# A change to a kernel

A Trainium2 kernel in raw Bass. Each change is traced through the code before it is run; then its result is given, and at the end why.

## The inputs

From the reference program:

~~~python
D_MODEL = 1024
BATCH = 1
SEQ = 512
DEPTH = 2
GRID_W = 64
CTX_LEN = 256
EPS = 1e-6
NEG_INF = -1e30
MIX_WIDTH = D_MODEL
A_GROUPS = 4
A_CHUNK = 128
A_WIDTH = MIX_WIDTH // 2
A_GDIM = A_WIDTH // A_GROUPS
B_HEADS = 8
B_WIDTH = MIX_WIDTH - A_WIDTH
B_HDIM = B_WIDTH // B_HEADS
NA_ROWS = 8
NA_COLS = 16
NA_QCB = NA_COLS
NA_KCB = 2 * NA_COLS
C_HEADS = 16
C_KV_HEADS = 4
C_HDIM = D_MODEL // C_HEADS
C_QBLOCK = 128
ROPE_THETA = 10000.0
D_FF = 2816
CONV_W = 3
N_EVEN = (DEPTH + 1) // 2
N_ODD = DEPTH // 2
IN_AB = 2 * A_WIDTH + 3 * B_WIDTH
IN_C = (C_HEADS + 2 * C_KV_HEADS) * C_HDIM
HEAD_DIM = 64
MLA_HEADS = 6
MLA_NOPE = 64
MLA_ROPE = 32
MLA_V = 64
MLA_QK = MLA_NOPE + MLA_ROPE
Q_LORA = 256
KV_LORA = 128
SWA_HEADS = 6
SWA_KV_HEADS = 2
SWA_GROUP = SWA_HEADS // SWA_KV_HEADS
WINDOW = 128
SB_HEADS = 4
BLOCK = 128
NUM_BUCKETS = 32
MAX_DISTANCE = 128
MLA_WIDTH = MLA_HEADS * MLA_V
SWA_WIDTH = SWA_HEADS * HEAD_DIM
SB_WIDTH = SB_HEADS * HEAD_DIM
def setup_inputs(seed=0):
    out = dict(first_inputs(seed))
    for name, value in second_inputs(seed + 1).items():
        if name != "x":
            out[name + "_2"] = value
    return out
def setup_inputs(seed=0):
    import zlib
    import numpy as np
    out = dict(_drawn_inputs(seed))
    spreads = {}
    factors = {'a_b_s': 2.946,
     'a_v_g': 5.291,
     'b_rpb': 5.953,
     'c_q_g': 8.0,
     'c_k_g': 8.0,
     'conv_b': 5.393,
     'q_a_norm_2': 8.0,
     'mla_q_norm_2': 8.0,
     'mla_k_norm_2': 8.0,
     'swa_q_norm_2': 7.894,
     'swa_k_norm_2': 8.0,
     'sinks_2': 200.0,
     'rel_bias_2': 2.862}
    for name, (base, spread) in spreads.items():
        noise = np.random.default_rng([zlib.crc32(name.encode()), seed]).standard_normal(out[name].shape)
        drawn = base * np.exp(spread * noise) if base else spread * noise
        out[name] = __import__('jax').numpy.asarray(drawn.astype(out[name].dtype))
    for name, factor in factors.items():
        out[name] = (out[name] * factor).astype(out[name].dtype)
    return out
~~~

## The kernel

This version passes the check below. Parts that the changes do not touch are left out, as marked.

~~~python
from contextlib import ExitStack
import numpy as np
import concourse.bass as bass
from concourse import mybir
F32 = mybir.dt.float32
F32R = mybir.dt.float32r
I32 = mybir.dt.int32
ALU = mybir.AluOpType
ACT = mybir.ActivationFunctionType
AX_X = mybir.AxisListType.X
P = 128
D = 1024
KT = D // P
TX = 512
TC = 256
T0 = TX + TC
DFF = 2816
NF = DFF // P
GRP = NF // 2
BANK = 512
CH = 1024
RAW = 6
HL = 3
EPS = 1e-6
EARLY = 2
FIRST = 6
LOOPS = True
NEG = -1e30
GRID = 64
# ... lines 30 to 32 left out
COLS = {}
NCOL = 0
# ... lines 35 to 39 left out
def parts(T):
    return [(0, TX)] if T == TX else [(0, TX), (TX, TC)]
# ... lines 42 to 47 left out
        self.K, self.sem = K, K.sem
        self.base, self.c_next = dict(K.total), len(K.chunks)
        counts = self.counts()
        self.ring_before, K.ring_now = K.ring_now, None
# ... lines 52 to 56 left out
    def counts(self):
        return {}
    def at(self, name, n=0):
        return self.base.get(name, 0) + n
# ... lines 61 to 68 left out
    def slot(self, T, i, n=None):
        w = 1024 if T == T0 else 512
        s = i % self.ring(T)
        return self.K.pf[:, s * w:s * w + (T if n is None else n)]
# ... lines 73 to 90 left out
    def free(self, T, i):
        return self.sem[f"out_free{i % self.ring(T)}"]
    def is_read(self, T, i):
        return self.at(f"out_free{i % self.ring(T)}", i // self.ring(T) + 1)
# ... lines 95 to 98 left out
    def pe(self, e): pass
    def act(self, e): pass
    def dve(self, e): pass
    def pool(self, e): pass
def add_chunk(K, src, a, b, used):
    K.chunks.append((src, a, b, used))
def up_chunk(K, w, col, used, n=P):
# ... lines 106 to 108 left out
def load_chunk(K, sp, c, n=0, src=None):
    if c < K.loaded or c >= len(K.chunks):
        return
    K.loaded = c + 1
    own, a, b, _ = K.chunks[c]
# ... lines 114 to 118 left out
def split_hi(K, act, c, n=0):
    if c >= len(K.chunks):
        return
    _, a, b, _ = K.chunks[c]
    act.wait_ge(K.sem[f"raw_in{c % RAW}"], 16 * (c // RAW + 1) + n * (16 * LC // RAW))
    if c >= HL:
        act.wait_ge(K.sem["out_ready"], K.chunks[c - HL][3] + n * LT)
    act.activation(K.whi[:, c % HL, 0:a * b], K.raw[:, c % RAW, 0:a * b], ACT.Copy).then_inc(K.sem["w_hi"], 1)
def split_lo(K, pool, c, n=0):
    if c >= len(K.chunks):
        return
    _, a, b, _ = K.chunks[c]
# ... lines 131 to 133 left out
def chunk_ops(K, pe, c, n=0):
    pe.wait_ge(K.sem["w_lo"], c + 1 + n * LC)
    _, a, b, _ = K.chunks[c]
    return [w[:, c % HL, 0:a * b].rearrange("p (a b) -> p a b", a=a) for w in (K.whi, K.wlo)]
def three(pe, out, lhs, rhs, first, last):
    (lh, ll), (rh, rl) = lhs, rhs
    pe.matmul(out, lh, rh, start=first, stop=False)
    pe.matmul(out, lh, rl, start=False, stop=False)
    return pe.matmul(out, ll, rh, start=False, stop=last)
class Start(Phase):
    def counts(self):
        return {"const_in": 16 * (len(self.K.consts) + 2), "rpb_in": 16, "first_in": 32}
    def sp(self, e):
        K = self.K
        e.dma_start(K.cols[:, :], K.io["cols"]).then_inc(K.sem["first_in"], 16)
        e.dma_start(K.ones[:, :], K.io["ones"]).then_inc(K.sem["first_in"], 16)
    def act(self, e):
        K = self.K
# ... lines 152 to 157 left out
    def dve(self, e):
        e.wait_ge(self.K.sem["first_in"], 32)
    def pe(self, e):
        e.wait_ge(self.K.sem["first_in"], 32)
class SiluRows(Phase):
    def __init__(self, K, vectors, start=False):
        self.vectors, self.start = vectors, start
        super().__init__(K)
    def counts(self):
        return {"rows_in": 16 * len(self.vectors), "silu_ready": len(self.vectors)}
    def sp(self, e):
        K = self.K
# ... lines 170 to 174 left out
    def act(self, e):
        K = self.K
        self.settled(e)
        e.wait_ge(K.sem["rows_in"], self.at("rows_in", 16 * len(self.vectors)))
        for v in range(len(self.vectors)):
            e.activation(self.row(v), K.ada_acc[:, v, :], ACT.Silu).then_inc(self.sem["silu_ready"], 1)
# ... lines 181 to 184 left out
    def dve(self, e):
        e.wait_ge(self.sem["silu_ready"], self.at("silu_ready", len(self.vectors)))
# ... lines 187 to 189 left out
    def act(self, e):
        self.loaded(e)
        for c in range(HL):
            split_hi(self.K, e, c)
    def pool(self, e):
        self.loaded(e)
        for c in range(HL):
            split_lo(self.K, e, c)
    def dve(self, e):
        self.loaded(e)
        for name, n, scale in (("qg", 1, 0.125), ("swq", 2, 0.125), ("mq", 2, 96 ** -0.5)):
            gain = self.K.cols[:, COLS[name]:COLS[name] + n]
            ins = e.tensor_scalar(gain, gain, scale, None, ALU.mult)
        ins.then_inc(self.K.sem["dve_step"], 1)
        e.wait_ge(self.K.sem["dve_step"], self.K.step())
    def pe(self, e):
        self.loaded(e)
class Ada:
    def __init__(self, K, tasks):
        self.K, self.tasks, self.t0, self.rows = K, tasks, K.ada_tasks, K.rows
        K.ada_tasks += len(tasks)
    def place(self, c):
        K = self.K
# ... lines 213 to 216 left out
        K, t = self.K, self.t0 + i
# ... lines 218 to 221 left out
        dst, there, _ = self.place(c)
# ... lines 223 to 226 left out
        K, t = self.K, self.t0 + i
# ... lines 228 to 233 left out
            dve.wait_ge(K.sem["ada_read"], t + n * 2)
# ... lines 235 to 241 left out
        K, t = self.K, self.t0 + i
# ... lines 243 to 247 left out
        ins.then_inc(K.sem["ada_read"], 1)
class AdaOnly(Phase):
    def __init__(self, K, tasks):
        super().__init__(K)
        self.ada = Ada(K, tasks)
# ... lines 253 to 257 left out
    def dve(self, e):
        for i in range(len(self.ada.tasks)):
            for q in range(8):
                self.ada.acc(e, i, q)
            self.ada.finish(e, i)
def newton(ph, e, total, r, tmp, T, i, n=1):
    K = ph.K
    e.scalar_tensor_tensor(out=tmp, in0=total, scalar=n * EPS, in1=r, op0=ALU.add, op1=ALU.mult).then_inc(ph.free(T, i), 1)
    e.wait_ge(ph.free(T, i), ph.is_read(T, i))
    e.scalar_tensor_tensor(out=tmp, in0=tmp, scalar=-0.5 / n, in1=r, op0=ALU.mult, op1=ALU.mult).then_inc(K.sem["dve_step"], 1)
# ... lines 268 to 274 stand in the diff
        self.sums = self.norm_y + (pre is not None)
        super().__init__(K)
        self.y_read = K.y_read if post is not None else None
    def counts(self):
        c = self.ring_counts(self.T, self.sums)
        c.update(sq_ready=8 * self.sums, sq_used=7 * self.sums, r0_ready=self.sums)
# ... lines 281 to 287 left out
            act.wait_ge(self.sem["h_ready"], self.at("h_ready", k + 1))
    def squares(self, act, n, src, ready):
        K, T = self.K, self.T
        for k in range(8):
            ready(act, k)
            if k >= 2:
                act.wait_ge(self.sem["sq_used"], self.at("sq_used", 7 * n + k - 1))
            act.activation(K.t1[:, k % 2, 0:T], src[:, k, 0:T], ACT.Square).then_inc(self.sem["sq_ready"], 1)
        act.wait_ge(self.sem["out_ready"], self.at("out_ready", n + 1))
        act.activation(K.rstd[:, 0:T], self.slot(T, n), ACT.Abs_reciprocal_sqrt, bias=K.eps[:, 0:1]).then_inc(self.sem["r0_ready"], 1)
    def act(self, e):
        K, T = self.K, self.T
        if self.norm_y:
# ... lines 301 to 309 stand in the diff
            self.take(e, T, n)
            for k in range(8):
                e.wait_ge(self.sem["sq_ready"], self.at("sq_ready", 8 * n + k + 1))
# ... lines 313 to 315 left out
                ins.then_inc(self.sem["sq_used" if k < 7 else "out_ready"], 1)
    def rsqrt(self, e, n):
        e.wait_ge(self.sem["r0_ready"], self.at("r0_ready", n + 1))
        newton(self, e, self.slot(self.T, n), self.K.rstd[:, 0:self.T], self.K.t2[:, 1, 0:self.T], self.T, n)
    def dve(self, e):
        K, T = self.K, self.T
        for s, _ in enumerate(parts(T)):
            if self.post is not None:
                g, gate, factor = self.post[s]
                dst = K.coef[:, 16 * s:16 * s + 8]
                if g is not None:
                    ins = e.tensor_tensor(dst, K.mod[:, gate:gate + 8], K.cols[:, g:g + 8], ALU.mult)
                else:
                    ins = e.tensor_scalar(dst, K.mod[:, gate:gate + 8], factor, None, ALU.mult)
# ... lines 330 to 340 stand in the diff
            for k in range(8):
                src = K.y[:, k, 0:T]
                self.y_read(e, k)
                if self.norm_y:
                    e.tensor_tensor(K.t2[:, k % 2, 0:T], src, K.rstd[:, 0:T], ALU.mult).then_inc(K.sem["dve_step"], 1)
                    e.wait_ge(K.sem["dve_step"], K.step())
                    src = K.t2[:, k % 2, 0:T]
                for s, (a, w) in enumerate(parts(T)):
                    ins = e.scalar_tensor_tensor(out=K.h[:, k, a:a + w], in0=src[:, a:a + w],
                                                 scalar=K.coef[:, 16 * s + k:16 * s + k + 1],
                                                 in1=K.h[:, k, a:a + w], op0=ALU.mult, op1=ALU.add)
                ins.then_inc(self.sem["h_ready"], 1)
        if self.pre is not None:
# ... lines 354 to 380 stand in the diff
        for job in jobs:
            col, n, tok, _ = job
            own = tuple(range(c, c + (n // P if n > P else 1)))
# ... lines 384 to 387 left out
        self.c0 = len(K.chunks)
        for i, ((col, n, tok, _), t, own) in enumerate(self.products):
            if t:
                continue
            cols = list(range(col, col + n, P))
# ... lines 393 to 397 left out
    def counts(self):
        return self.ring_counts(self.T, len(self.products))
# ... lines 400 to 408 left out
    def two(self, w, own, k):
        s = [c % HL for c in own]
        if len(s) == 1:
            return w[:, s[0], k * P:(k + 1) * P].unsqueeze(1).to_broadcast([P, 2, P])
        step = abs(s[1] - s[0])
# ... lines 414 to 420 stand in the diff
                for k in range(8):
                    if i == 0 and self.x_wait:
                        self.x_wait(e, k)
# ... lines 424 to 426 left out
            else:
                e.wait_ge(K.sem["w_lo"], own[-1] + 1)
                for t in range(self.half):
                    out = self.slot(T, i)[:, t * 2 * P:(t + 1) * 2 * P].rearrange("p (j c) -> p j c", j=2)
                    for k in range(8):
                        if i == 0 and t == 0 and self.x_wait:
                            self.x_wait(e, k)
                        q = (tok + t) * P
# ... lines 435 to 444 stand in the diff
            else:
                e.wait_ge(self.sem["out_ready"], self.at("out_ready", i + 1))
                src = self.slot(T, i).rearrange("p (t c) -> p t c", t=self.half)[:, :, 0:n]
                read(e, src, tok).then_inc(self.free(T, i), 1)
                for c in own if tok else ():
                    split_hi(self.K, e, c + HL)
    def dve(self, e):
        for i in range(self.n):
            for g, q in self.rows_at(i):
# ... lines 454 to 464 stand in the diff
        self.c0 = len(K.chunks)
        out0 = self.base.get("out_ready", 0)
        for j in range(GRP + 1):
            if j < GRP:
                for q in range(4):
                    up_chunk(K, w_up, self.up_col(j, q), out0 + self.up_tile(j, q) + 1)
            if j > 0:
# ... lines 472 to 478 stand in the diff
                 act_lo=2 * GRP)
        return c
    def up_col(self, j, q):
        return (self.a_col, self.g_col)[q % 2] + (2 * j + q // 2) * P
    def up_chunk_of(self, j, q):
        return self.c0 + (q if j == 0 else 6 * j - 2 + q)
    def down_chunk_of(self, j, q):
        return self.c0 + 6 * j - 2 + (4 if j < GRP else 0) + q
    def up_tile(self, j, q):
        return q if j == 0 else 12 * j - 8 + q
    def down_tile(self, j, m):
        return 12 * j - 8 + (4 if j < GRP else 0) + m
    def free_n(self, n):
        return n * (LT // self.ring(self.T))
    def take_n(self, pe, i, n):
        if isinstance(n, int) and i < self.ring(self.T):
            self.take(pe, self.T, i)
        else:
            pe.wait_ge(self.sem[f"out_free{i % self.ring(self.T)}"], self.at(f"out_free{i % self.ring(self.T)}", i // self.ring(self.T) + self.free_n(n)))
    def run(self, e, body, mod=False):
        n2 = len([x for x in self.ada.tasks if len(x) == 2]) if mod else 0
        n1 = len(self.ada.tasks) - n2 if mod else 0
        first, end = 1, GRP
# ... lines 502 to 517 left out
    def sp(self, e):
        K = self.K
# ... lines 520 to 541 left out
        first = 1
        if LOOPS:
# ... lines 544 to 546 left out
            first = 2 * pairs + 1
            K.loaded += (pairs - 1) * LC
        for j in range(first, GRP):
            body(j, 0)
    def pe(self, e):
# ... lines 552 to 564 stand in the diff
                    ins.then_inc(self.sem["out_ready"], 1)
            if j > 0:
                e.wait_ge(self.sem["act_lo"], self.at("act_lo", 2 * j + n * 4))
                ws = [chunk_ops(K, e, self.down_chunk_of(j, q), n) for q in range(2)]
                b = (j - 1) % 2
                for m in range(8):
                    i = self.down_tile(j, m)
                    self.take_n(e, i, n)
                    for q, (wh, wl) in enumerate(ws):
                        for a, w in parts(T):
                            ins = three(e, self.slot(T, i)[:, a:a + w],
# ... lines 576 to 581 stand in the diff
        def body(e, j, n):
            for i in range(2) if j < GRP else ():
                for q in (2 * i, 2 * i + 1):
                    t = self.up_tile(j, q)
                    split_hi(K, e, self.up_chunk_of(j, q) + HL, n)
                    e.wait_ge(self.sem["out_ready"], self.at("out_ready", t + 1 + n * LT))
                    if j > 0:
                        e.wait_ge(self.sem["act_lo"], self.at("act_lo", 2 * (j - 1) + i + 1 + n * 4))
                    dst = (K.t1, K.t2)[q % 2][:, i, 0:T]
                    if self.conv is not None:
                        c = self.conv + 4 * (2 * j + i + (q % 2) * NF) + n * 16
                        e.activation(dst, self.slot(T, t), ACT.Identity, bias=K.cols[:, bass.ds(c + 3, 1)],
                                              scale=K.cols[:, bass.ds(c + 1, 1)]).then_inc(self.sem["tap"], 1)
                    elif q % 2:
                        e.activation(dst, self.slot(T, t), ACT.Silu).then_inc(self.sem["gate"], 1)
                if self.conv is not None:
                    e.wait_ge(self.free(T, t), self.is_read(T, t) + self.free_n(n))
                    e.activation(K.t2[:, i, 0:T], K.t2[:, i, 0:T], ACT.Silu).then_inc(self.sem["gate"], 1)
                e.wait_ge(self.sem["prod"], self.at("prod", 2 * j + i + 1 + n * 4))
                if j > 1:
                    e.wait_ge(self.sem["out_ready"], self.at("out_ready", self.down_tile(j - 1, 7) + 1 + n * LT))
# ... lines 603 to 609 stand in the diff
        def body(e, j, n):
            ada = self.ada if self.has_ada(j) else None
            for i in range(2) if j < GRP else ():
                for q in (2 * i, 2 * i + 1):
# ... lines 614 to 628 left out
                    elif q % 2:
                        e.wait_ge(self.sem["gate"], self.at("gate", 2 * j + i + 1 + n * 4))
                        e.tensor_tensor(K.t1[:, i, 0:T], self.slot(T, t - 1), K.t2[:, i, 0:T], ALU.mult).then_inc(self.sem["prod"], 1)
# ... lines 632 to 634 left out
                    for r in ((0, 1), (2, 3), (4,), (5,))[q] if ada else ():
                        ada.acc(e, j - 1, r, n)
# ... lines 637 to 644 stand in the diff
                if ada and m in (1, 4):
# ... lines 646 to 652 stand in the diff
        if self.conv is not None:
            K.steps += 4 * GRP
        self.run(e, body, True)
    def step_n(self, e, ins, j, q, n):
        ins.then_inc(self.K.sem["dve_step"], 1)
        e.wait_ge(self.K.sem["dve_step"], self.steps0 + 4 * j + q + 1 + n * 8)
    def pool(self, e):
        K, T = self.K, self.T
# ... lines 661 to 665 left out
                    e.wait_ge(self.sem["gate"], self.at("gate", 2 * j + i + 1 + n * 4))
# ... lines 667 to 669 left out
                                         K.ahi[:, j % 2, i, 0:T].bitcast(F32), ALU.subtract).then_inc(self.sem["act_lo"], 1)
# ... lines 671 to 675 left out
    def counts(self):
        c = self.ring_counts(T0, 4)
        c.update(var_ready=1, std_ready=1, v_ready=1)
        return c
    def dve(self, e):
        K = self.K
# ... lines 682 to 685 left out
        ins.then_inc(K.sem["dve_step"], 1)
        e.wait_ge(K.sem["dve_step"], K.step())
# ... lines 688 to 691 left out
        e.reciprocal(K.bag[:, :, 1], K.bag[:, :, 1]).then_inc(K.sem["dve_step"], 1)
        e.wait_ge(K.sem["dve_step"], K.step())
# ... lines 694 to 698 left out
            e.wait_ge(self.sem["out_ready"], self.at("out_ready", g + 1))
# ... lines 700 to 705 left out
    def act(self, e):
        K = self.K
        e.wait_ge(self.sem["var_ready"], self.at("var_ready", 1))
        e.activation(K.bag[:, :, 1], K.bag[:, :, 1], ACT.Sqrt, bias=K.eps[:, 0:1]).then_inc(self.sem["std_ready"], 1)
    def pe(self, e):
        K = self.K
# ... lines 712 to 717 left out
            ins.then_inc(self.sem["out_ready"], 1)
class Split(Phase):
    def __init__(self, K, srcs, T, ready, first=0):
        self.srcs, self.T, self.first, self.ready = srcs, T, first, ready
        super().__init__(K)
    def counts(self):
        return {"mix_hi": len(self.srcs), "mix_lo": len(self.srcs)}
    def act(self, e):
        K, T = self.K, self.T
        self.drained(e)
        e.wait_ge(self.sem[self.ready], self.at(self.ready))
        for i, src in enumerate(self.srcs):
            e.activation(K.xhi[:, self.first + i, 0:T], src, ACT.Copy).then_inc(self.sem["mix_hi"], 1)
    def pool(self, e):
        K, T = self.K, self.T
# ... lines 733 to 735 left out
                                     ALU.subtract).then_inc(self.sem["mix_lo"], 1)
class Heads:
    def __init__(self, heads, tiles, out, half=0, biased=False, diag=False, sinks=None):
        self.heads, self.tiles, self.out, self.half = heads, tiles, out, half
        self.biased, self.diag, self.sinks = biased, diag, sinks
class Bias:
    def __init__(self, n, raws, load, prepare, tile, free):
        self.n, self.raws, self.load, self.prepare, self.tile, self.free = n, raws, load, prepare, tile, free
class Attn(Phase):
    def __init__(self, K, groups, bias=None):
        self.groups, self.bias, self.pt_all = groups, bias, K.pt
# ... lines 747 to 754 left out
        self.ada_read = K.ada_tasks
# ... lines 756 to 798 left out
        K, bias = self.K, self.bias
# ... lines 800 to 802 left out
        e.wait_ge(K.sem["ada_read"], self.ada_read)
# ... lines 804 to 814 left out
        bias = self.bias
# ... lines 816 to 824 left out
        K, n = self.K, len(self.steps)
# ... lines 826 to 875 left out
        e.wait_ge(self.sem["mix_lo"], self.at("mix_lo"))
# ... lines 877 to 922 left out
        K, n = self.K, len(self.steps)
# ... lines 924 to 936 left out
                    e.tensor_reduce(m, x[:, w:], AX_X, ALU.max).then_inc(K.sem["dve_step"], 1)
                    e.wait_ge(K.sem["dve_step"], K.step())
                e.tensor_tensor_reduce(out=x[:, 0:w], in0=x[:, 0:w], in1=bias, scale=1.0, scalar=first, op0=ALU.add,
                                       op1=ALU.max, accum_out=m).then_inc(K.sem["dve_step"], 1)
                e.wait_ge(K.sem["dve_step"], K.step())
# ... lines 942 to 945 left out
                e.tensor_tensor(d, d, K.causal[:, :], ALU.add).then_inc(K.sem["dve_step"], 1)
                e.wait_ge(K.sem["dve_step"], K.step())
# ... lines 948 to 952 left out
                e.tensor_tensor(total, total, self.stat(3, s, j), ALU.add).then_inc(K.sem["dve_step"], 1)
                e.wait_ge(K.sem["dve_step"], K.step())
            e.reciprocal(r, total).then_inc(K.sem["dve_step"], 1)
            e.wait_ge(K.sem["dve_step"], K.step())
# ... lines 957 to 973 left out
class HeadNorm(Phase):
    def __init__(self, K, T, tiles, start=None, chunks=()):
        self.T, self.tiles, self.start = T, tiles, start
# ... lines 977 to 983 left out
        self.c0 = len(K.chunks)
        self.chunks = chunks
        for i, (w, col, n) in enumerate(chunks):
            up_chunk(K, w, col, self.base["out_ready"] + self.place["tile", i] + 1, n)
    def counts(self):
        c = self.ring_counts(self.T, len(self.order))
        n = len(self.tiles)
        c.update(sq_ready=n, r0_ready=n, qn_ready=n, qc_ready=sum(t["rope"] is not None for t in self.tiles))
        return c
# ... lines 993 to 995 left out
    def pe(self, e):
        K, T = self.K, self.T
# ... lines 998 to 1008 stand in the diff
                        for a, w in parts(T):
                            ins = three(e, out[:, a:a + w], (wh[:, k, :], wl[:, k, :]),
# ... lines 1011 to 1013 left out
            elif kind == "sum":
                e.wait_ge(self.sem["sq_ready"], self.at("sq_ready", j + 1))
                for a, w in parts(T):
                    ins = e.matmul(out[0:f, a:a + w], t["sum"], K.t1[0:f, j % 2, a:a + w], start=True, stop=True)
            else:
# ... lines 1019 to 1024 stand in the diff
        e.wait_ge(self.sem["out_ready"], self.at("out_ready"))
        def tile(j):
# ... lines 1027 to 1029 left out
            e.wait_ge(self.sem["out_ready"], self.at("out_ready", i + 1))
# ... lines 1031 to 1033 left out
        def guess(j):
            i, t = self.place["sum", j], self.tiles[j]
            f = t["dst"].shape[0]
            e.wait_ge(self.sem["out_ready"], self.at("out_ready", i + 1))
# ... lines 1038 to 1041 left out
            e.activation(self.rq(j, T)[0:f], self.slot(T, i)[0:f], ACT.Abs_reciprocal_sqrt,
                                  bias=K.eps[0:f, 0:1], scale=1.0 / t["n"]).then_inc(self.sem["r0_ready"], 1)
# ... lines 1044 to 1049 left out
        K, T = self.K, self.T
        e.wait_ge(self.sem["cs_ready"], self.at("cs_ready"))
        def norm(j):
            i, t = self.place["sum", j], self.tiles[j]
            f = t["dst"].shape[0]
            e.wait_ge(self.sem["r0_ready"], self.at("r0_ready", j + 1))
# ... lines 1056 to 1088 left out
    def __init__(self, K, groups):
        self.groups = groups
        super().__init__(K)
    def counts(self):
        c = self.ring_counts(TX, len(self.groups))
        c.update(sq_ready=sum(len(g[0]) for g in self.groups), sq_used=sum(len(g[0]) - 1 for g in self.groups),
                 r0_ready=len(self.groups), gn_ready=len(self.groups))
        return c
# ... lines 1097 to 1133 left out
    def __init__(self, K):
        self.pos, self.rtmp = K.pos_i, K.rtmp
        super().__init__(K)
    def counts(self):
        return {"ang_ready": 2, "cs_ready": 2}
# ... lines 1139 to 1174 left out
    def act(self, e):
        K = self.K
        e.wait_ge(self.sem["ang_ready"], self.at("ang_ready", 2))
        for t in (K.cosT, K.sinT):
            e.activation(t, t, ACT.Sin).then_inc(self.sem["cs_ready"], 1)
class BiasTable(Phase):
    def __init__(self, K, heads, tables):
        self.pos, self.heads, self.tables = K.pos_i, heads, tables
        super().__init__(K)
    def counts(self):
        return {"bias_ready": 1}
# ... lines 1186 to 1232 left out
    def __init__(self, K, heads, tables):
        self.heads, self.tables = heads, tables
        super().__init__(K)
    def counts(self):
        return {"bias_kept": 16 * len(self.heads)}
# ... lines 1238 to 1247 left out
    def __init__(self, K, heads):
        self.heads, self.pairs = heads, len(heads) // 2
        super().__init__(K)
    def counts(self):
        n, np_ = 8 * self.pairs, self.pairs
        return dict(z_ready=n, st_abs=2 * n, st_e=n, st_nl=n, a_ready=n, lg_ready=n, st_exp=n,
                    so_ready=np_, st_done=np_)
# ... lines 1255 to 1369 left out
    def __init__(self, K, uq, ukv):
        self.uq, self.ukv = uq, ukv
        super().__init__(K)
    def counts(self):
        return dict(self.ring_counts(TX, 4), mw_in=32)
# ... lines 1375 to 1389 left out
    def act(self, e):
        K = self.K
        for t in range(4):
            e.wait_ge(self.sem["out_ready"], self.at("out_ready", t + 1))
            e.activation(K.va[:, t, :], self.slot(TX, t)[:, 0:384], ACT.Copy).then_inc(self.free(TX, t), 1)
# ... lines 1395 to 1403 left out
def copy_to(dst, rows=slice(None), scale=1.0):
    return lambda e, src: e.activation(dst, src[rows], ACT.Copy, scale=scale)
# ... lines 1406 to 1408 left out
    def step(self):
        self.steps += 1
        return self.steps
def build(nc, io, out, stop=None):
# ... lines 1413 to 1417 left out
    with ExitStack() as ctx:
# ... lines 1419 to 1484 left out
        ng2 = lambda l, i: COLS["norm_g_2"] + 8 * (3 * l + i)
        def x_ready(ph, e, k):
            e.wait_ge(ph.sem["x_ready"], ph.at("x_ready", k - 7))
        def proj(T, w, jobs, wait=None, cls=Proj, **kw):
            ph = cls(K, T, w, jobs, **kw)
# ... lines 1490 to 1498 stand in the diff
        K.ada_first = at(0, FIRST * D).rearrange("p (a n) -> p a n", a=FIRST)
        AdaOnly(K, mods[0:EARLY])
# ... lines 1501 to 1511 left out
        jobs = [(1024 + g * P, P, False, copy_to(qT[:, g, :], scale=0.125)) for g in range(4)]
# ... lines 1513 to 1566 left out
        def tile1(dst, gain, rope, n=64, sums=None):
            return dict(dst=dst, gain=K.cols[0:dst.shape[0], gain:gain + 1], rope=rope, n=n,
                        sum=K.ones64[:, :] if sums is None else sums,
                        keep=lambda e, src, dst=dst: e.activation(dst, src, ACT.Copy))
# ... lines 1571 to 1577 stand in the diff
        K.pt = pt1
        Attn(K, [Heads([(pair(qT1, h, 0, TX), pair(kT1, QC[h] // 4, 0, T0), own(v1, QC[h] // 4, 64))
# ... lines 1580 to 1629 left out
            return lambda e, src: e.activation(dst, src[0:96], ACT.Copy)
        def keep_k(dst):
            def keep(e, src):
# ... lines 1633 to 1639 stand in the diff
            Rope2(K)
            jobs = [(g * P, P, False, copy_to(cq[:, g, :])) for g in range(2)]
            jobs += [(256, P, False, copy_to(K.ckv[:, 0, :])),
# ... lines 1643 to 1673 left out
                Attn(K, groups)
            c = COLS["out_norm"] + 8 * l
# ... lines 1676 to 1695 stand in the diff
        self.what, self.tasks = what, K.ada_tasks
        super().__init__(K)
    def counts(self):
        return {"table_in": 16 * len(self.what)}
# ... lines 1700 to 1709 left out
class U(Phase):
    def __init__(self, K, w):
        super().__init__(K)
        self.c0 = len(K.chunks)
        for g in range(4):
            up_chunk(K, w, g * P, self.base["out_ready"] + g + 1)
    def counts(self):
        c = self.ring_counts(T0, 4)
        c["ya_done"] = 4
        return c
# ... lines 1720 to 1740 left out
    def dve(self, e):
        K = self.K
        for g in range(4):
            e.wait_ge(self.free(T0, g), self.is_read(T0, g))
            e.tensor_tensor(K.sT[:, g, :], K.sT[:, g, :], K.t1[:, g % 2, :], ALU.mult).then_inc(self.sem["ya_done"], 1)
    def pool(self, e):
        for g in range(4):
# ... lines 1748 to 1760 stand in the diff
        @block.sync
        def _(sp):
# ... lines 1763 to 1765 left out
        def _(pe):
# ... lines 1767 to 1769 left out
        def _(act):
# ... lines 1771 to 1773 left out
        def _(dve):
# ... lines 1775 to 1777 left out
        def _(pool):
# ... lines 1779 to 1860 left out
~~~

## The check

Each version is built for the chip and then run in the instruction-level simulator with its race detector on. The run must end, and the outputs must be finite and agree with the reference within bounds. A version can fail by a data race, a semaphore race, a deadlock, NaN or inf, wrong values, a read of memory that it has not written, or a refusal by the build. The simulator fills memory that was never written with NaN and refuses most reads of bytes that still belong to an earlier tile. The race detector takes semaphore waits and drains, with what follows from them, as order. Queue order serves between TensorE's matmuls and transposes, except in the row-tile case below; on another engine it does not order a compute instruction's write after an earlier compute instruction's read, whatever the distance. It also counts as data races, when nothing orders them, two engines on one PSUM bank and 32-partition quadrant, reads included; two matmuls from different row tiles of one tiling mode into one bank and quadrant; and two Pool instructions in which different Q7 cores both read or both write the same 16 partitions, the cores being counted from each operand's start partition. A wait on an engine's compute instruction covers its earlier compute instructions. Most reads of SBUF or PSUM bytes last written under another tensor's name are refused, padding included.

## Change 1, to the kernel above

~~~diff
--- before.py
+++ after.py
@@ -268,7 +268,49 @@
     e.wait_ge(K.sem["dve_step"], K.step())
     e.scalar_tensor_tensor(out=r, in0=tmp, scalar=1.5, in1=r, op0=ALU.add, op1=ALU.mult).then_inc(K.sem["dve_step"], 1)
     e.wait_ge(K.sem["dve_step"], K.step())
-class Norm(Phase):
+class Modulated(Phase):
+    def product(self, k):
+        n = 2 if self.T == T0 else 3
+        a = k % n * self.T
+        return self.K.t2[:, :, :].rearrange("p a t -> p (a t)")[:, a:a + self.T]
+    def gains(self, e, s):
+        K = self.K
+        g, _, scale = self.pre[s]
+        e.scalar_tensor_tensor(
+            out=K.coef[:, 16 * s + 8:16 * s + 16], in0=K.mod[:, scale:scale + 8],
+            scalar=1.0, in1=K.cols[:, g:g + 8], op0=ALU.add, op1=ALU.mult).then_inc(K.sem["dve_step"], 1)
+        e.wait_ge(K.sem["dve_step"], K.step())
+    def high(self, e):
+        K = self.K
+        for k in range(8):
+            e.wait_ge(self.sem["xm_full"], self.at("xm_full", k + 1))
+            for s, (a, w) in enumerate(parts(self.T)):
+                shift = self.pre[s][1] + k
+                ins = e.activation(K.xhi[:, k, a:a + w], self.product(k)[:, a:a + w], ACT.Identity,
+                                   bias=K.mod[:, shift:shift + 1])
+            ins.then_inc(self.sem["xm_hi"], 1)
+    def low(self, e):
+        K, T = self.K, self.T
+        for i in range(9):
+            if i < 8:
+                n = 2 if T == T0 else 3
+                if i >= n:
+                    e.wait_ge(self.sem["x_ready"], self.at("x_ready", i - n + 1))
+                for s, (a, w) in enumerate(parts(T)):
+                    ins = e.scalar_tensor_tensor(out=self.product(i)[:, a:a + w], in0=K.h[:, i, a:a + w],
+                                                 scalar=K.coef[:, 16 * s + 8 + i:16 * s + 9 + i],
+                                                 in1=K.rstd[:, a:a + w], op0=ALU.mult, op1=ALU.mult)
+                ins.then_inc(self.sem["xm_full"], 1)
+            if i > 0:
+                k = i - 1
+                e.wait_ge(self.sem["xm_hi"], self.at("xm_hi", k + 1))
+                for s, (a, w) in enumerate(parts(T)):
+                    shift = self.pre[s][1] + k
+                    ins = e.scalar_tensor_tensor(out=K.xlo[:, k, a:a + w], in0=self.product(k)[:, a:a + w],
+                                                 scalar=K.mod[:, shift:shift + 1],
+                                                 in1=K.xhi[:, k, a:a + w].bitcast(F32), op0=ALU.add, op1=ALU.subtract)
+                ins.then_inc(self.sem["x_ready"], 1)
+class Norm(Modulated):
     def __init__(self, K, T, post, pre):
         self.T, self.post, self.pre = T, post, pre
         self.norm_y = post is not None and post[0][0] is not None
@@ -301,9 +343,7 @@
             self.squares(e, 0, K.y, self.y_read)
         if self.pre is not None:
             self.squares(e, self.sums - 1, K.h, self.h_there)
-            for k in range(8):
-                e.wait_ge(self.sem["xm_full"], self.at("xm_full", k + 1))
-                e.activation(K.xhi[:, k, 0:T], K.t2[:, k % 2, 0:T], ACT.Copy).then_inc(self.sem["xm_hi"], 1)
+            self.high(e)
     def pe(self, e):
         K, T = self.K, self.T
         for n in range(self.sums):
@@ -330,11 +370,7 @@
                 ins.then_inc(K.sem["dve_step"], 1)
                 e.wait_ge(K.sem["dve_step"], K.step())
             if self.pre is not None:
-                g, _, scale = self.pre[s]
-                e.scalar_tensor_tensor(
-                    out=K.coef[:, 16 * s + 8:16 * s + 16], in0=K.mod[:, scale:scale + 8],
-                    scalar=1.0, in1=K.cols[:, g:g + 8], op0=ALU.add, op1=ALU.mult).then_inc(K.sem["dve_step"], 1)
-                e.wait_ge(K.sem["dve_step"], K.step())
+                self.gains(e, s)
         if self.norm_y:
             self.rsqrt(e, 0)
         if self.post is not None:
@@ -354,27 +390,74 @@
             if self.post is not None:
                 e.wait_ge(self.sem["h_ready"], self.at("h_ready", 8))
             self.rsqrt(e, self.sums - 1)
-            for k in range(8):
-                if k >= 2:
-                    e.wait_ge(self.sem["x_ready"], self.at("x_ready", k - 1))
-                e.tensor_tensor(K.t2[:, k % 2, 0:T], K.h[:, k, 0:T], K.rstd[:, 0:T], ALU.mult).then_inc(K.sem["dve_step"], 1)
-                e.wait_ge(K.sem["dve_step"], K.step())
-                for s, (a, w) in enumerate(parts(T)):
-                    shift = self.pre[s][1] + k
-                    ins = e.tensor_scalar(K.t2[:, k % 2, a:a + w], K.t2[:, k % 2, a:a + w],
-                                          K.coef[:, 16 * s + 8 + k:16 * s + 9 + k], K.mod[:, shift:shift + 1],
-                                          ALU.mult, ALU.add)
-                ins.then_inc(self.sem["xm_full"], 1)
-    def pool(self, e):
-        K, T = self.K, self.T
-        if self.pre is not None:
-            for k in range(8):
-                e.wait_ge(self.sem["xm_hi"], self.at("xm_hi", k + 1))
-                e.tensor_tensor(K.xlo[:, k, 0:T], K.t2[:, k % 2, 0:T], K.xhi[:, k, 0:T].bitcast(F32),
-                                         ALU.subtract).then_inc(self.sem["x_ready"], 1)
+            self.low(e)
+class PreNorm(Modulated):
+    def __init__(self, K, pre):
+        self.T, self.pre = TX, [pre]
+        super().__init__(K)
+        self.h_done, self.ada_read, self.summed = K.h_done, K.ada_tasks, 0
+        self.split_after = {6: [], 8: []}
+        K.phases[-2].norm = self
+    def counts(self):
+        return dict(sq_ready=8, sq_used=8, r0_ready=1, xm_full=8, xm_hi=8, x_ready=8)
+    def total(self):
+        return self.K.pf[:, 6 * BANK:7 * BANK]
+    def square(self, k):
+        a = k % 3 * TX
+        return self.K.t1[:, :, :].rearrange("p a t -> p (a t)")[:, a:a + TX]
+    def sum(self, e, k):
+        if k < 0:
+            return
+        if k == 0:
+            e.wait_ge(self.sem["ada_read"], self.ada_read)
+        self.summed = k + 1
+        e.wait_ge(self.sem["sq_ready"], self.at("sq_ready", k + 1))
+        e.matmul(self.total(), self.K.mean_d[:, :], self.square(k), start=(k == 0),
+                 stop=(k == 7)).then_inc(self.sem["sq_used"], 1)
+    def pe(self, e):
+        for k in range(self.summed, 8):
+            self.sum(e, k)
+    def act(self, e):
+        K = self.K
+        e.preload_act_table_set("abs_reciprocal_sqrt_and_small")
+        e.wait_ge(self.sem["act_lo"], self.at("act_lo"))
+        for k in range(8):
+            self.h_done(e, k)
+            if k >= 3:
+                e.wait_ge(self.sem["sq_used"], self.at("sq_used", k - 2))
+            e.activation(self.square(k), K.h[:, k, 0:TX], ACT.Square).then_inc(self.sem["sq_ready"], 1)
+            for c in self.split_after[6] if k == 6 else ():
+                split_hi(K, e, c)
+        e.wait_ge(self.sem["sq_used"], self.at("sq_used", 8))
+        e.activation(K.rstd[:, 0:TX], self.total(), ACT.Abs_reciprocal_sqrt, bias=K.eps[:, 0:1]).then_inc(self.sem["r0_ready"], 1)
+        for c in self.split_after[8]:
+            split_hi(K, e, c)
+        self.high(e)
+    def dve(self, e):
+        K = self.K
+        self.gains(e, 0)
+        e.wait_ge(self.sem["r0_ready"], self.at("r0_ready", 1))
+        r, tmp = K.rstd[:, 0:TX], K.t2[:, 1, 0:TX]
+        e.scalar_tensor_tensor(out=tmp, in0=self.total(), scalar=EPS, in1=r, op0=ALU.add, op1=ALU.mult).then_inc(K.sem["dve_step"], 1)
+        e.wait_ge(K.sem["dve_step"], K.step())
+        e.scalar_tensor_tensor(out=tmp, in0=tmp, scalar=-0.5, in1=r, op0=ALU.mult, op1=ALU.mult).then_inc(K.sem["dve_step"], 1)
+        e.wait_ge(K.sem["dve_step"], K.step())
+        e.scalar_tensor_tensor(out=r, in0=tmp, scalar=1.5, in1=r, op0=ALU.add, op1=ALU.mult).then_inc(K.sem["dve_step"], 1)
+        e.wait_ge(K.sem["dve_step"], K.step())
+        self.low(e)
+class Gate:
+    def __init__(self, gate, factor):
+        self.gate, self.factor = gate, factor
+    def begin(self, K, e):
+        e.tensor_scalar(K.coef[:, 0:8], K.mod[:, self.gate:self.gate + 8], self.factor, None,
+                        ALU.mult).then_inc(K.sem["dve_step"], 1)
+        e.wait_ge(K.sem["dve_step"], K.step())
+    def add(self, K, e, m, product):
+        return e.scalar_tensor_tensor(out=K.h[:, m, 0:TX], in0=product, scalar=K.coef[:, m:m + 1],
+                                      in1=K.h[:, m, 0:TX], op0=ALU.mult, op1=ALU.add)
 class Proj(Phase):
-    def __init__(self, K, T, w, jobs, x_wait=None, tasks=()):
-        self.T, self.x_wait = T, x_wait
+    def __init__(self, K, T, w, jobs, x_wait=None, tasks=(), gate=None):
+        self.T, self.x_wait, self.gate, self.norm = T, x_wait, gate, None
         self.half = T // P // 2
         self.products = []
         c = len(K.chunks)
@@ -414,7 +497,20 @@
         return w[:, min(s):min(s) + step + 1:step, k * P:(k + 1) * P]
     def pe(self, e):
         K, T = self.K, self.T
-        for i, ((_, n, _, _), tok, own) in enumerate(self.products):
+        pair = 2 if self.x_wait and all(tok is None for _, tok, _ in self.products[:2]) else 0
+        for i in range(pair):
+            self.take(e, T, i)
+        ws = [chunk_ops(K, e, own[0]) for _, _, own in self.products[:pair]]
+        for k in range(8) if pair else ():
+            self.x_wait(e, k)
+            for i, (wh, wl) in enumerate(ws):
+                n = self.products[i][0][1]
+                for a, w in parts(T):
+                    ins = three(e, self.slot(T, i)[0:n, a:a + w], (wh[:, k, :], wl[:, k, :]),
+                                (K.xhi[:, k, a:a + w], K.xlo[:, k, a:a + w]), k == 0, k == 7)
+                if k == 7:
+                    ins.then_inc(self.sem["out_ready"], 1)
+        for i, ((_, n, _, _), tok, own) in list(enumerate(self.products))[pair:]:
             self.take(e, T, i)
             if tok is None:
                 wh, wl = chunk_ops(K, e, own[0])
@@ -435,10 +531,18 @@
                         ins = three(e, out, (K.xhi[:, k, q:q + P], K.xlo[:, k, q:q + P]),
                                     (self.two(K.whi, own, k), self.two(K.wlo, own, k)), k == 0, k == 7)
             ins.then_inc(self.sem["out_ready"], 1)
+            if self.norm:
+                self.norm.sum(e, i - 2)
     def act(self, e):
         T = self.T
         for i, ((_, n, _, read), tok, own) in enumerate(self.products):
             if tok is None:
+                if self.gate:
+                    if i < 5:
+                        split_hi(self.K, e, own[0] + HL)
+                    else:
+                        self.norm.split_after[6 if i == 5 else 8].append(own[0] + HL)
+                    continue
                 split_hi(self.K, e, own[0] + HL)
                 e.wait_ge(self.sem["out_ready"], self.at("out_ready", i + 1))
                 read(e, self.slot(T, i)).then_inc(self.free(T, i), 1)
@@ -454,11 +558,17 @@
                 self.ada.acc(e, g, q)
                 if q == 7:
                     self.ada.finish(e, g)
+        if self.gate:
+            self.gate.begin(self.K, e)
+            for m in range(8):
+                e.wait_ge(self.sem["out_ready"], self.at("out_ready", m + 1))
+                self.gate.add(self.K, e, m, self.slot(self.T, m)).then_inc(self.free(self.T, m), 1)
     def pool(self, e):
         for i in range(self.n):
             split_lo(self.K, e, self.c0 + i + HL)
 class Ffn(Phase):
-    def __init__(self, K, T, w_up, w_down, a_col, g_col, conv, tasks):
+    def __init__(self, K, T, w_up, w_down, a_col, g_col, conv, tasks, gate=None):
+        self.gate, self.norm = gate, None
         self.T, self.w_up, self.w_down, self.a_col, self.g_col, self.conv = T, w_up, w_down, a_col, g_col, conv
         super().__init__(K)
         self.ada = Ada(K, tasks)
@@ -472,7 +582,7 @@
                 for q in range(2):
                     add_chunk(K, w_down[(2 * (j - 1) + q) * P:(2 * j - 1 + q) * P, :].rearrange("p (a n) -> p a n", a=1),
                               1, D, out0 + self.down_tile(j, 7) + 1)
-        K.y_read = lambda e, k: e.wait_ge(self.free(T, self.down_tile(GRP, k)), self.is_read(T, self.down_tile(GRP, k)))
+        K.y_read = K.h_done = lambda e, k: e.wait_ge(self.free(T, self.down_tile(GRP, k)), self.is_read(T, self.down_tile(GRP, k)))
     def counts(self):
         c = self.ring_counts(self.T, 12 * GRP)
         c.update(tap=4 * GRP if self.conv is not None else 0, gate=2 * GRP, prod=2 * GRP, act_hi=2 * GRP,
@@ -552,13 +662,24 @@
         K, T = self.K, self.T
         def body(e, j, n):
             if j < GRP:
-                for q in range(4):
+                if j == 0:
+                    ws = []
+                    for q in range(2):
+                        self.take_n(e, q, n)
+                        ws.append(chunk_ops(K, e, self.up_chunk_of(0, q), n))
+                    for k in range(8):
+                        e.wait_ge(self.sem["x_ready"], self.at("x_ready", k - 7))
+                        for q, (wh, wl) in enumerate(ws):
+                            for a, w in parts(T):
+                                ins = three(e, self.slot(T, q)[:, a:a + w], (wh[:, k, :], wl[:, k, :]),
+                                            (K.xhi[:, k, a:a + w], K.xlo[:, k, a:a + w]), k == 0, k == 7)
+                            if k == 7:
+                                ins.then_inc(self.sem["out_ready"], 1)
+                for q in range(4) if j > 0 else (2, 3):
                     i = self.up_tile(j, q)
                     self.take_n(e, i, n)
                     wh, wl = chunk_ops(K, e, self.up_chunk_of(j, q), n)
                     for k in range(8):
-                        if j == 0 and q == 0:
-                            e.wait_ge(self.sem["x_ready"], self.at("x_ready", k - 7))
                         for a, w in parts(T):
                             ins = three(e, self.slot(T, i)[:, a:a + w], (wh[:, k, :], wl[:, k, :]),
                                         (K.xhi[:, k, a:a + w], K.xlo[:, k, a:a + w]), k == 0, k == 7)
@@ -576,6 +697,8 @@
                                         (wh[:, 0, m * P:(m + 1) * P], wl[:, 0, m * P:(m + 1) * P]),
                                         (K.ahi[:, b, q, a:a + w], K.alo[:, b, q, a:a + w]), q == 0, q == 1)
                     ins.then_inc(self.sem["out_ready"], 1)
+                    if j == GRP and self.norm:
+                        self.norm.sum(e, m - 2)
         self.run(e, body)
     def act(self, e):
         K, T = self.K, self.T
@@ -603,7 +726,10 @@
                 e.activation(K.ahi[:, j % 2, i, 0:T], K.t1[:, i, 0:T], ACT.Copy).then_inc(self.sem["act_hi"], 1)
             if j > 0:
                 for q in range(2):
-                    split_hi(K, e, self.down_chunk_of(j, q) + HL, n)
+                    if j == GRP and self.norm:
+                        self.norm.split_after[8].append(self.down_chunk_of(j, q) + HL)
+                    else:
+                        split_hi(K, e, self.down_chunk_of(j, q) + HL, n)
         self.run(e, body)
     def dve(self, e):
         K, T = self.K, self.T
@@ -637,8 +763,8 @@
             for m in range(8) if j > 0 else ():
                 t = self.down_tile(j, m)
                 e.wait_ge(self.sem["out_ready"], self.at("out_ready", t + 1 + n * LT))
-                if j == 1 and not LOOPS:
-                    ins = e.tensor_copy(K.y[:, m, 0:T], self.slot(T, t))
+                if self.gate:
+                    ins = self.gate.add(K, e, m, self.slot(T, t))
                 else:
                     ins = e.tensor_tensor(K.y[:, m, 0:T], K.y[:, m, 0:T], self.slot(T, t), ALU.add)
                 ins.then_inc(self.free(T, t), 1)
@@ -646,7 +772,9 @@
                     ada.acc(e, j - 1, 6 + m // 4, n)
             if ada:
                 ada.finish(e, j - 1, n)
-        if LOOPS:
+        if self.gate:
+            self.gate.begin(K, e)
+        else:
             for m in range(8):
                 e.memset(K.y[:, m, 0:T], 0.0)
         self.steps0 = K.steps
@@ -998,11 +1126,14 @@
         for i, (kind, j) in enumerate(self.order):
             t = self.tiles[j]
             f = t["dst"].shape[0]
-            self.take(e, T, i)
-            if i == 0 and self.start:
-                self.start(self, e)
+            if i >= 2 or not self.start:
+                self.take(e, T, i)
             out = self.slot(T, i)
             if kind == "tile":
+                if i < 2 and self.start:
+                    if i == 1:
+                        self.first(e)
+                    continue
                 if self.chunks:
                     wh, wl = chunk_ops(K, e, self.c0 + j)
                     for k in range(8):
@@ -1019,6 +1150,19 @@
                 e.wait_ge(self.sem["qn_ready"], self.at("qn_ready", j + 1))
                 ins = e.matmul(out[0:f, 0:TX], t["rope"][0], t["dst"][:, 0:TX], start=True, stop=True)
             ins.then_inc(self.sem["out_ready"], 1)
+    def first(self, e):
+        K, T = self.K, self.T
+        for i in range(2):
+            self.take(e, T, i)
+        ws = [chunk_ops(K, e, self.c0 + i) for i in range(2)]
+        for k in range(8):
+            self.start(self, e, k)
+            for i, (wh, wl) in enumerate(ws):
+                for a, w in parts(T):
+                    ins = three(e, self.slot(T, i)[:, a:a + w], (wh[:, k, :], wl[:, k, :]),
+                                (K.xhi[:, k, a:a + w], K.xlo[:, k, a:a + w]), k == 0, k == 7)
+                if k == 7:
+                    ins.then_inc(self.sem["out_ready"], 1)
     def act(self, e):
         K, T = self.K, self.T
         self.settled(e)
@@ -1490,9 +1634,9 @@
             if wait:
                 ph.x_wait = lambda e, k: wait(ph, e, k)
             return ph
-        def w_out(T, w, wait):
-            ph = proj(T, w, [(m * P, P, False, copy_to(K.y[:, m, 0:T])) for m in range(8)], wait)
-            K.y_read = lambda e, k: e.wait_ge(ph.free(T, k), ph.is_read(T, k))
+        def w_out(T, w, wait, gate=None):
+            ph = proj(T, w, [(m * P, P, False, copy_to(K.y[:, m, 0:T])) for m in range(8)], wait, gate=gate)
+            K.y_read = K.h_done = lambda e, k: e.wait_ge(ph.free(T, k), ph.is_read(T, k))
         Start(K)
         mods = [(L0X + 8 * g, L0C + 8 * g) if g < 8 else (L0X + 8 * g,) for g in range(12)]
         K.rows = SiluRows(K, (0, 1), start=True)
@@ -1571,7 +1715,7 @@
         K.rq = lambda j, T: rq1[:, j % 2, 0:T]
         w_qkv = io["w_qkv_c"]
         HeadNorm(K, T0, [tile1(kT1[:, g, :], COLS["kg"], rope1) for g in range(2)],
-                 lambda ph, e: e.wait_ge(ph.sem["x_ready"], ph.at("x_ready")), [(w_qkv, D + g * P, P) for g in range(2)])
+                 x_ready, [(w_qkv, D + g * P, P) for g in range(2)])
         proj(T0, w_qkv, [(D + 256, 256, True, tokens_to(v1, 0))])
         HeadNorm(K, TX, [tile1(qT1[:, g, :], COLS["qg"], rope1) for g in range(8)], None,
                  [(w_qkv, g * P, P) for g in range(8)])
@@ -1633,7 +1777,7 @@
                 e.activation(dst[64:96], pe_[0:32, 0, :], ACT.Copy)
                 return e.activation(dst[0:64], src[0:64], ACT.Copy)
             return keep
-        def mixer2(l):
+        def mixer2(l, gate):
             w = io["w_in2"][l]
             col = lambda name, i: K.cols[:, COLS[name] + i:COLS[name] + i + 1]
             Load(K, [(K.pos_i, io["pos"].to_broadcast([P, TX])), (K.negones, io["negones"])])
@@ -1676,20 +1820,21 @@
             GroupNorm(K, [([mix[:, i, :] for i in g], [K.cols[:, c + i:c + i + 1] for i in g], P * len(g))
                           for g in (range(3), range(3, 6), range(6, 8))])
             Split(K, [mix[:, i, :] for i in range(8)], TX, "gn_ready")
-            w_out(TX, io["w_out2"][l], lambda ph, e, k: e.wait_ge(ph.sem["mix_lo"], ph.at("mix_lo", k - 7)))
+            w_out(TX, io["w_out2"][l], lambda ph, e, k: e.wait_ge(ph.sem["mix_lo"], ph.at("mix_lo", k - 7)), gate)
         for l in range(2):
             m = M2[l]
             Ffn(K, TX, io["w_gu1"][l], io["w_dn1"][l], DFF, 0, None,
-                [(M2[1] + 8 * g,) for g in range(9)] if l == 0 else [])
-            Norm(K, TX, [(None, m + 16, 0.5)], [(ng2(l, 1), m + 24, m + 32)])
+                [(M2[1] + 8 * g,) for g in range(9)] if l == 0 else [], Gate(m + 16, 0.5))
+            PreNorm(K, (ng2(l, 1), m + 24, m + 32))
             if stop == f"s1_{l}":
                 return finish(K, nc, out)
-            mixer2(l)
-            Norm(K, TX, [(None, m + 40, 1.0)], [(ng2(l, 2), m + 48, m + 56)])
+            mixer2(l, Gate(m + 40, 1.0))
+            PreNorm(K, (ng2(l, 2), m + 48, m + 56))
             if stop == f"s2_{l}":
                 return finish(K, nc, out)
-            Ffn(K, TX, io["w_gu2"][l], io["w_dn2"][l], DFF, 0, None, [])
-            Norm(K, TX, [(None, m + 64, 0.5)], [(ng2(1, 0), M2[1], M2[1] + 8)] if l == 0 else None)
+            Ffn(K, TX, io["w_gu2"][l], io["w_dn2"][l], DFF, 0, None, [], Gate(m + 64, 0.5))
+            if l == 0:
+                PreNorm(K, (ng2(1, 0), M2[1], M2[1] + 8))
         finish(K, nc, out)
 class Load(Phase):
     def __init__(self, K, what):
@@ -1748,13 +1893,15 @@
             split_lo(self.K, e, self.c0 + g + HL)
 class Store(Phase):
     def __init__(self, K, out, T):
-        self.out_ap, self.T = out, T
+        self.out_ap, self.T, self.h_done = out, T, K.h_done
         super().__init__(K)
     def sp(self, e):
         K = self.K
-        e.wait_ge(self.sem["h_ready"], self.at("h_ready"))
-        e.dma_start(self.out_ap.rearrange("(k p) t -> p k t", p=P), K.h[:, :, 0:self.T]).then_inc(K.sem["stored"], 16)
-        e.wait_ge(K.sem["stored"], 16)
+        rows = self.out_ap.rearrange("(k p) t -> p k t", p=P)
+        for k in range(8):
+            self.h_done(e, k)
+            e.dma_start(rows[:, k, :], K.h[:, k, 0:self.T]).then_inc(K.sem["stored"], 16)
+        e.wait_ge(K.sem["stored"], 8 * 16)
 def finish(K, nc, out):
     Store(K, out, out.shape[1])
     with nc.Block() as block:
~~~

### Trace

1. Hunks in diff order.
- `Modulated`: product slots in `t2`, `gains` into `coef[8:16]`, `high` on ACT (`xhi`, `xm_hi`), `low` on DVE (`xlo`, `xm_full`, `x_ready`). `Norm` uses these and loses its `pool` body.
- `PreNorm`: squares in `t1`, sum in PSUM columns 6*BANK to 7*BANK, `sq_ready`, `sq_used`, `r0_ready`, and deferred splits in `split_after`.
- `Gate`: `coef[0:8]` and the update of `h`.
- `Proj`: a paired start for two products, `norm.sum(e, i - 2)` in PE, deferred splits in ACT, `gate.add` in DVE.
- `Ffn`: paired start at j == 0, sums at j == GRP, deferred down splits, `gate.add` instead of `y`.
- `HeadNorm.first`: paired start.
- `w_out`, `mixer2` and the layer loop pass gates; `h_done` is added.
- `Store`: eight DMAs, 128 counts on `stored`.

2. Product slots. For TX, n = 3, so slots start at columns 0, 512 and 1024 and end at 1536 = 2*768. For T0, n = 2, slots at 0 and 768. The old code used `K.t2[:, 1, 0:T]` with T = 768, so the width fits if a row is exactly 768; a wider row fits as well.

3. Can `low` block itself? With n = 2: i=0 writes product 0; i=1 writes product 1, waits `xm_hi` 1, makes `x_ready` 1; i=2 waits `x_ready` 1, already issued. With n = 3, i=3 waits for 1, while i=1 and i=2 have issued 1 and 2. At i=8 only the k=7 part runs. ACT reads a product before its `xm_hi`, and DVE waits for that before reading `xhi`. The slot rewrite is ordered by `x_ready`. No fault.

4. PreNorm on DVE. `tmp` is `t2` columns 768 to 1279, overlapping products 1 and 2. The last Newton operation reads `tmp`, then `e.wait_ge(K.sem["dve_step"], K.step())` closes it before `low`. ACT reads the total before `r0_ready`, and DVE reads the bank after that wait, so the two engines do not share the bank at once. The Trainium skill's PSUM page counts two readers of one bank and quadrant as a collision, and the wait prevents that.

5. Bank 6 against Ada: PE runs `e.wait_ge(self.sem["ada_read"], self.ada_read)` before the first sum. Ada's place and the ring size are in left-out lines, so that part rests on those.

6. FFN followed by PreNorm. At j == GRP PE computes down tile m, then calls `sum(m - 2)`. At m=2 it needs square 0. ACT defers both final `split_hi` calls to `split_after[8]`, so it leaves the FFN without waiting for down tile 7. It waits `act_lo`, then `h_done` 0, which DVE supplies after down tile 0. Is `act_lo` independent of tile 2? The last Pool subtraction is of j = 10, before these tiles. Square 0 is reachable; at m=7 PE needs square 5, which needs h 5. Squares from 3 need `sq_used` k-2: square 5 needs sum 2, issued at m=4. `PreNorm.pe` does sums 6 and 7. No cycle here.

7. The deferred FFN chunks. The last down chunks are c0+64 and c0+65, plus HL gives entries 1 and 2 of the next weights; entry 0 came from chunk 63, down chunk of j=10. ACT makes the deferred ones after the square root and before `high`. The consumer pair needs entries 0 and 1 plus `x_ready`, so nothing in PreNorm waits for that consumer.

8. `w_out` with a gate. Let its chunks be c0 to c7, one per 128-column product, and B the `out_ready` base. HL = 3, so c0, c1 and c2 are split ahead. ACT runs:
- i=0: `split_hi` of c3, waiting on c0's `used`, B+1.
- i=1: c4, waits B+2.
- i=2: c5, waits B+3.
- i=3: c6, waits B+4.
- i=4: c7, waits B+5.
The wait is `act.wait_ge(K.sem["out_ready"], K.chunks[c - HL][3] + n * LT)`. The `used` values are set in a left-out line, but `split_hi` overwrites slot c % HL, so product 3 must have finished before c6 replaces c3. A smaller value would leave PE's reads unordered.
Only i = 5, 6 and 7 are deferred. The `continue` leads to `PreNorm.act`, where squares begin.

9. PE in the same phase. `x_wait` is set by the `mix_lo` lambda and both first products are plain, so `pair` = 2. Products 0 and 1 end: `out_ready` = B+1, B+2. The remaining loop starts at i=2: product 2 uses c2, increments to B+3, and then `self.norm.sum(e, i - 2)` is `sum(e, 0)`.
Is `norm` set here? `K.phases[-2].norm = self` runs when the PreNorm after `mixer2` is built, directly behind `w_out`, before block emission in `finish`. So it is set on this Proj.
`sum(0)` does `e.wait_ge(self.sem["sq_ready"], self.at("sq_ready", k + 1))`, the PreNorm's own base plus 1. That base already contains every GroupNorm square, so no old increment satisfies it.

10. Does ACT reach square 0? At B+3 it can finish i=0, 1 and 2 (c3, c4, c5). At i=3 it waits for B+4, the end of product 3. PE issues product 3 only after `sum(0)`, which waits for square 0, queued on ACT behind the splits of c6 and c7. The sole source of that `sq_ready` increment is `PreNorm.act`. The cycle is PE at `sq_ready` and ACT at `out_ready` B+4. DVE can update h 0 to 2, Pool can split c5; neither increments either semaphore.
Engine queues do not reorder these: ACT is strict FIFO by the Trainium skill's tensor-engine page, and PE's only reordering is pulling weight loads ahead.

11. Contrast with step 6: there both splits depending on late tiles were deferred. Here the splits for i=3 and i=4 remain in front of the squares, while the sums begin two products in. The hang is certain on every schedule.

12. Other places. `HeadNorm.first` takes slots 0 and 1 and both chunks lie within the three ahead; it skips the first two tiles and runs at i == 1. This holds if the order starts with two tiles, which a left-out line sets. `Store` waits for 8*16, matching eight DMAs of 16. `Gate.begin` waits its own `dve_step`. The removed `y` zeroing goes with its uses in gated FFNs.

13. Weighing. Before the first gated `w_out`, nothing printed shows a race: slot rewrites, `rstd` and the total bank close on waits. The fault met first should be the PE and ACT cycle in layer 0's `w_out`: PE holds product 3 behind square 0, and ACT holds square 0 behind product 3. The forecast is a deadlock.

Verdict before the run: it deadlocks (chance of passing: 4 in 100).

### Result

The version deadlocked.

~~~text
DeadlockException: Deadlock detected!
simulate(): machine quiescent with 58 timeline(s) still parked — deadlock:
  core 0 I-10090: parked on SemWait { wait: SyncWait { sync_type: semaphore, id: 109, ant_name: Some("sq_ready"), wait_mode: sem_ge_imm, wait_value: Some(118), wait_reg: None }, receive_overhead_ns: 29 }
  core 0 I-10
~~~

## Trying a fix

Step 10 found this cycle. The parked wait, `sq_ready` at 118, is likely `sum(0)` in the gated `w_out`; the message is cut before the other engines. The sums must trail product 4, because c7's split stands before the squares.

~~~diff
--- before.py
+++ after.py
@@ -533,5 +533,5 @@
             ins.then_inc(self.sem["out_ready"], 1)
             if self.norm:
-                self.norm.sum(e, i - 2)
+                self.norm.sum(e, i - 4)
     def act(self, e):
         T = self.T
~~~

`sum(0)` now follows product 4, whose increment to B+5 releases the last split before the squares. Square 3 then needs sum 0, and square 6 needs sum 3, issued after product 7; `PreNorm.pe` makes sums 4 to 7 through `summed`. The c8 split needs only B+6. No new cycle shows. The ring size, the use of bank 6 and orders never reached before remain the risk. Chance of passing: 85 in 100.

The patched version passed the check.

The pass confirms that `sum(0)` was placed too early. `i - 4` cures the cycle and keeps the interleaving, though the patched version was not run on a chip. Four sums instead of two now remain for `PreNorm.pe`. Issuing squares between the splits in `Proj.act` would be another place to mend. "The c8 split needs only B+6" is not exact: `split_hi` also waits on `raw_in`, and B+6 rests on the left-out `used`.

## Why change 1 failed

An engine's wait must not stand ahead of work that the awaited increment needs through another engine's queue. The rule comes from the code's waits and from the skill's in-order queues (ScalarE strict FIFO, TensorE pulling only weight loads ahead). Before the change the sums stood in `Norm.pe`, behind all the products of `w_out`, so every weight split could complete first. A chip would hang too.

The trace in hindsight. The forecast was right, by the right cause. Steps 8 to 10 decided it. One phrase is false, in step 11: "the sums begin two products in". `sum(0)` follows product 2, the third, at B+3, as steps 9 and 10 have it. Step 5 (Ada's place), step 8 (`used`) and step 12 (HeadNorm's order) rested on left-out lines. The pass of the patched version supports, within this check, the unchanged FFN sums at m - 2, the product slots, the paired starts and `Store`, though no run tested any of these alone. No second fault showed.

To carry over. When work of a later phase is interleaved into one engine's loop, list for each of its waits everything queued ahead of the producer on the other engine, and check that none of it needs an increment from work issued after that wait. Weight splits that reuse a slot of depth `HL` are such hidden waits.
